# A change to a kernel

A Trainium2 kernel in Tile. Each change is traced through the code before it is run; then its result is given, and at the end why.

## The inputs

From the reference program:

~~~python
D_MODEL = 1024
BATCH = 1
SEQ = 1024
DEPTH = 1
CHUNK = 64
LEFT_CHUNKS = 8
BAND = (LEFT_CHUNKS + 1) * CHUNK
Q_BLOCK = 128
MLA_HEADS = 8
MLA_Q_RANK = 256
MLA_KV_RANK = 128
MLA_NOPE = 64
MLA_ROPE = 32
MLA_QK = MLA_NOPE + MLA_ROPE
MLA_V = 64
ROPE_THETA = 10000.0
CA_HEADS = 8
CA_HEAD_DIM = 64
REL_CLIP = 128
D_MIX = MLA_HEADS * MLA_V + CA_HEADS * CA_HEAD_DIM
D_IN = MLA_Q_RANK + MLA_KV_RANK + MLA_ROPE + 3 * CA_HEADS * CA_HEAD_DIM
D_FF = 2816
CONV_WIDTH = 3
N_MOD = 6
EPS = 1e-6
NEG_INF = -1e30
kernel_name = "hybrid_mla_chunkband_convffn_adaln"
_drawn_inputs = setup_inputs
def setup_inputs(seed: int = 0) -> dict:
    key = jax.random.key(seed)
    ks = jax.random.split(key, 24)
    f32 = jnp.float32
    def nrm(k, shape, fan_in):
        return jax.random.normal(k, shape, f32) * (fan_in ** -0.5)
    def gain(k, shape):
        return 1.0 + 0.05 * jax.random.normal(k, shape, f32)
    L = DEPTH
    x = jax.random.normal(ks[0], (BATCH, SEQ, D_MODEL), f32)
    c = jax.random.normal(ks[1], (BATCH, D_MODEL), f32)
    offsets = jax.random.randint(ks[2], (BATCH, 1), 0, 4096, dtype=jnp.int32)
    positions = (offsets + jnp.arange(SEQ, dtype=jnp.int32)[None, :]).astype(jnp.int32)
    return {
        "x": x,
        "c": c,
        "positions": positions,
        "w_ada": nrm(ks[3], (L, D_MODEL, N_MOD * D_MODEL), D_MODEL),
        "b_ada": 0.02 * jax.random.normal(ks[4], (L, N_MOD * D_MODEL), f32),
        "g_attn_norm": gain(ks[5], (L, D_MODEL)),
        "w_in": nrm(ks[6], (L, D_MODEL, D_IN), D_MODEL),
        "g_q_latent": gain(ks[7], (L, MLA_Q_RANK)),
        "g_kv_latent": gain(ks[8], (L, MLA_KV_RANK)),
        "w_q_up": nrm(ks[9], (L, MLA_Q_RANK, MLA_HEADS * MLA_QK), MLA_Q_RANK),
        "w_kv_up": nrm(ks[10], (L, MLA_KV_RANK, MLA_HEADS * (MLA_NOPE + MLA_V)), MLA_KV_RANK),
        "g_mla_q": gain(ks[11], (L, MLA_QK)),
        "g_mla_k": gain(ks[12], (L, MLA_QK)),
        "g_ca_q": gain(ks[13], (L, CA_HEAD_DIM)),
        "g_ca_k": gain(ks[14], (L, CA_HEAD_DIM)),
        "rel_bias": 0.5 * jax.random.normal(ks[15], (L, CA_HEADS, 2 * REL_CLIP + 1), f32),
        "w_out": nrm(ks[16], (L, D_MIX, D_MODEL), D_MIX),
        "g_mlp_norm": gain(ks[17], (L, D_MODEL)),
        "w_up": nrm(ks[18], (L, D_MODEL, 2 * D_FF), D_MODEL),
        "conv_w": nrm(ks[19], (L, CONV_WIDTH, 2 * D_FF), CONV_WIDTH),
        "conv_b": 0.02 * jax.random.normal(ks[20], (L, 2 * D_FF), f32),
        "w_down": nrm(ks[21], (L, D_FF, D_MODEL), D_FF),
    }
def setup_inputs(seed=0):
    import zlib
    import numpy as np
    out = dict(_drawn_inputs(seed))
    spreads = {}
    factors = {'g_attn_norm': 8.0,
     'g_q_latent': 8.0,
     'g_kv_latent': 5.771,
     'g_mla_q': 8.0,
     'g_mla_k': 8.0,
     'g_ca_q': 8.0,
     'g_ca_k': 8.0,
     'conv_b': 18.254,
     'g_mlp_norm': 6.295}
    for name, (base, spread) in spreads.items():
        noise = np.random.default_rng([zlib.crc32(name.encode()), seed]).standard_normal(out[name].shape)
        drawn = base * np.exp(spread * noise) if base else spread * noise
        out[name] = __import__('jax').numpy.asarray(drawn.astype(out[name].dtype))
    for name, factor in factors.items():
        out[name] = (out[name] * factor).astype(out[name].dtype)
    return out
~~~

## The kernel

This version passes the check below. Parts that the changes do not touch are left out, as marked.

~~~python
import math
from contextlib import ExitStack
import numpy as np
import concourse.bacc as bacc
import concourse.bass as bass
import concourse.tile as tile
from concourse import mybir
from concourse.bass_utils import run_bass_kernel_spmd
from concourse.masks import make_identity
F32 = mybir.dt.float32
F32R = mybir.dt.float32r
F16 = mybir.dt.float16
# ... lines 13 to 16 left out
AX = mybir.AxisListType
PSUM = bass.MemoryType.PSUM
MUL, ADD, SUB, MIN, MAX = ALU.mult, ALU.add, ALU.subtract, ALU.min, ALU.max
P = 128
D = 1024
S = 1024
NT = S // P
ND = D // P
# ... lines 25 to 27 left out
BIG = 1e30
QR, KVR, ROPE, NOPE, VD = 256, 128, 32, 64, 64
QK = NOPE + ROPE
HD = 64
# ... lines 32 to 44 stand in the diff
C_RB = 159
C_CV = 167
NC_PACK = C_CV + 44 * 4
TWO_PI = 2.0 * math.pi
# ... lines 49 to 51 left out
def layer_kernel(ctx, tc, I, out):
    nc = tc.nc
    pe, act, dve, pool, sp = nc.tensor, nc.scalar, nc.vector, nc.gpsimd, nc.sync
    def f32(ap):
        return ap.bitcast(F32)
    def scale_pool(o, i, s):
        pool.tensor_scalar(o, i, s, 1.0, op0=MUL, op1=MUL)
    def hi_of(eng, o, i):
        if eng == "a":
            act.activation(o, i, AF.Copy)
        elif eng == "p":
            pool.tensor_scalar(o, i, 1.0, 0.0, op0=MUL, op1=ADD)
        else:
            dve.tensor_copy(o, i)
    def lo_of(eng, o, i, hi):
        (pool if eng == "p" else dve).tensor_tensor(o, i, f32(hi), op=SUB)
    cst = ctx.enter_context(tc.tile_pool(name="cst", bufs=1))
    dram = ctx.enter_context(tc.tile_pool(name="dram", bufs=1, space=bass.MemoryType.DRAM))
    oT_d = dram.tile([ND, P, S], F32, name="oT_d")
    part_d = dram.tile([NT, P, D], F32, name="part_d")
    ga_d = dram.tile([P, D], F32, name="ga_d")
    x1_d = dram.tile([NT, P, D], F32, name="x1_d")
    g_d = dram.tile([NF, P, S], F32, name="g_d")
    pk = cst.tile([P, NC_PACK], F32, name="pk")
    sp.dma_start(pk[:], I["pack"])
    pos_i = cst.tile([P, NT], I32, name="pos_i")
    sp.dma_start(pos_i[:], I["pos"])
    ident = cst.tile([P, P], F32, name="ident")
    make_identity(nc, ident)
    ones = cst.tile([P, P], F32, name="ones")
# ... lines 82 to 87 stand in the diff
    gk_ca = cst.tile([P, 1], F32, name="gk_ca")
    dve.scalar_tensor_tensor(gk_ca[:], pk[:, C_CAQ:C_CAQ + 1], -(HD ** -0.5),
                             pk[:, C_CAK:C_CAK + 1], op0=MUL, op1=MUL)
    gk_m = cst.tile([P, 1], F32, name="gk_m")
    dve.scalar_tensor_tensor(gk_m[:QK], pk[:QK, C_MQ:C_MQ + 1], -(QK ** -0.5),
                             pk[:QK, C_MK:C_MK + 1], op0=MUL, op1=MUL)
    dve.memset(gk_m[NOPE:QK], -(QK ** -0.5))
    def rsqrt_mean(r, ss, n, cols=None):
        sc = ss if cols is None else ss[:, cols]
        pool.tensor_scalar(sc, sc, 1.0 / n, EPS, op0=MUL, op1=ADD)
        pool.tensor_tensor(r, ss, nhalf[:].to_broadcast(list(r.shape)), op=ALU.pow)
    right = tc.tile_pool(name="hw", bufs=1, side="right")
    hw = right.__enter__()
    att_pg = tc.tile_pool(name="apg", bufs=1, side="left")
    apg = att_pg.__enter__()
# ... lines 103 to 106 left out
    psA = tc.tile_pool(name="psA", bufs=1, space=PSUM)
    ps = psA.__enter__()
    startp = tc.tile_pool(name="start", bufs=1, side="left")
    st = startp.__enter__()
    def rtile(name, shape=(P, 512), dt=F32):
        return apg.tile(list(shape), dt, name=name, tag="R", bufs=4)
    def qtile(name):
        return apg.tile([P, 512], F32, name=name, tag="sq", bufs=2)
    def atile(name):
        return apg.tile([P, 256], F32, name=name, tag="A", bufs=3)
    def pgtile(shape, dt, name):
        return apg.tile(shape, dt, name=name, tag="pg", bufs=6)
    def gemm3(pt, pairs, start=True, stop=True):
        n = len(pairs)
        for i, (sh, sl, mh, ml) in enumerate(pairs):
            pe.matmul(pt, sh, mh, start=(start and i == 0), stop=False)
            pe.matmul(pt, sh, ml, start=False, stop=False)
            pe.matmul(pt, sl, mh, start=False, stop=(stop and i == n - 1))
    trail = []
    def gemm3_f(pt, pairs, step=GSTEP):
# ... lines 127 to 135 left out
    def load_w(name, src, ncol, he="a", ssw=None):
        tiles = []
        for k in range(ND):
            if ncol <= 256:
                w = hw.tile([P, 2, 256], F32R, name=f"{name}s{k}", tag="ws", bufs=16)
                hi, lo = w[:, 0, :ncol], w[:, 1, :ncol]
            else:
                wh = hw.tile([P, 512], F32R, name=f"{name}h{k}", tag="ws", bufs=16)
                wl = hw.tile([P, 512], F32R, name=f"{name}l{k}", tag="ws", bufs=16)
                hi, lo = wh[:, :ncol], wl[:, :ncol]
# ... lines 146 to 170 left out
    csb = st.tile([P, D], F32, name="csb")
    sp.dma_start(csb[:], I["c_rep"])
    act.activation(csb[:], csb[:], AF.Silu)
    bsc = st.tile([P, ND], F32, name="bsc")
    dve.tensor_scalar(bsc[:], pk[:, C_B + 8:C_B + 16], 1.0, None, op0=ADD)
    load_ada(0)
    for t in range(NT):
        xt = xs[t]
        junk = st.tile([P, D], mybir.dt.bfloat16, name=f"xj{t}", tag="hv", bufs=2)
        act.activation(junk[:], xt[:], AF.Square, accum_out=ssx[:, t:t + 1])
# ... lines 181 to 187 stand in the diff
            return buf[cnt[0] // 4 % 6][:, cnt[0] % 4]
        def rnd(src, q):
            o = T()
            dve.tensor_scalar(o, src, q, MAGIC, op0=MUL, op1=ADD)
            dve.tensor_scalar(o, o, MAGIC, None, op0=SUB)
            return o
        def fma(n, c, b):
            o = T()
            dve.scalar_tensor_tensor(o, n, c, b, op0=MUL, op1=ADD)
            return o
        p1 = _grid(TWO_PI, 2.0 ** -9)
# ... lines 199 to 212 left out
        nm = rnd(rem, 2.0 ** -8)
        lo = fma(nm, -(2.0 ** 8), rem)
        tot = reduce(lo)
        for n, w in ((nh, 2.0 ** 20), (nm, 2.0 ** 8)):
            c = w - round(w / TWO_PI) * TWO_PI
            c1 = _grid(c, 2.0 ** -9)
# ... lines 219 to 232 left out
        for tab, c0 in ((tabq, C_RQ), (tabk, C_RK)):
# ... lines 234 to 240 left out
    def mod_transpose(src, k, h, row, pspool, psum_tag, pb, hpool, tag, tmp, nbuf, heng, leng):
        pt = pspool.tile([P, 512], F32, name=f"ht_ps{row}_{k}_{h}", tag=psum_tag, bufs=pb)
        for j in range(4):
            pe.transpose(pt[:, j * P:(j + 1) * P], src(j), ident[:])
        pg = hpool.tile([P, 2, 512], F32R, name=f"hT{row}_{k}_{h}", tag=tag, bufs=nbuf)
        a, b = modT[:, row, k:k + 1], modT[:, row + 1, k:k + 1]
        v = tmp.tile([P, 512], F32, name=f"hv{row}_{k}_{h}", tag="hv", bufs=2)
        if heng == "a":
            act.activation(pg[:, 0], pt[:], AF.Identity, scale=a, bias=b)
        act.activation(v[:], pt[:], AF.Identity, scale=a, bias=b)
        if heng != "a":
            hi_of(heng, pg[:, 0], v[:])
        lo_of(leng, pg[:, 1], v[:], pg[:, 0])
# ... lines 254 to 260 stand in the diff
        tmp = cst.tile([P, 1], F32, name=f"adat{d}", tag="adat", bufs=2)
        for i, (init, o) in enumerate(((bsc[:, d:d + 1], tmp[:]), (pk[:, C_B + d:C_B + d + 1], modT[:, 1, d:d + 1]))):
            w = wada[2 * d + i]
            dve.tensor_tensor_reduce(w[:], w[:], csb[:], 1.0, init, MUL, ADD, accum_out=o)
        dve.tensor_tensor(modT[:, 0, d:d + 1], tmp[:], pk[:, C_GA + d:C_GA + d + 1], op=MUL)
        for h in range(2):
            hT[d, h] = mod_transpose(lambda j: xs[4 * h + j][:, d * P:(d + 1) * P], d, h, 0, ps, ("T", "pv")[h], 1,
                                     hw, "hT", st, 16, "ap"[h], "pv"[h])
# ... lines 269 to 277 stand in the diff
    def pow2_scale(nm, ssw, b2, n, fac):
        t = cst.tile([P, 3, ND], F32, name=f"vs{nm}")
        dve.tensor_tensor(t[:, 0, :n], ssw, b2, op=MUL)
        pt = ps.tile([P, 512], F32, name=f"vsp{nm}", tag="mm", bufs=2)
        pe.matmul(pt[:, :n], ones[:], t[:, 0, :n], start=True, stop=True)
        dve.tensor_reduce(t[:, 1, 0:1], pt[:, :n], axis=AX.X, op=ADD)
        dve.tensor_scalar(t[:, 1, 0:1], t[:, 1, 0:1], fac, 1e-30, op0=MUL, op1=ADD)
        pool.tensor_tensor(t[:, 1, 1:2], t[:, 1, 0:1], nhalf[:], op=ALU.pow)
        ab = cst.tile([P, 2], F32, name=f"vab{nm}")
        dve.tensor_scalar(t[:, 2, 0:1].bitcast(I32), t[:, 1, 1:2].bitcast(I32), 0x7F800000, None, op0=ALU.bitwise_and)
        dve.reciprocal(t[:, 2, 1:2], t[:, 2, 0:1])
# ... lines 289 to 295 stand in the diff
    hb2 = cst.tile([P, ND], F32, name="hb2")
    dve.tensor_tensor(hb2[:], modT[:, 0, :], modT[:, 0, :], op=MUL)
    dve.scalar_tensor_tensor(hb[:], hb[:], 1.0 / D, hb2[:], op0=MUL, op1=ADD)
    gb2 = cst.tile([P, 1], F32, name="gb2")
    dve.tensor_tensor(gb2[:], pk[:, C_GKL:C_GKL + 1], pk[:, C_GKL:C_GKL + 1], op=MUL)
    def qk_norm(src_psum, nm, qn, j0):
        raw = rtile(f"raw{nm}")
        act.activation(raw[:], src_psum, AF.Copy)
        sq = qtile(f"sq{nm}")
        act.activation(sq[:], raw[:], AF.Square)
        ss = cst.tile([P, 8], F32, name=f"ss{nm}", tag="ss", bufs=4)
        r = cst.tile([P, 8], F32, name=f"r{nm}", tag="rr", bufs=4)
        dve.tensor_reduce(ss[:], sq[:].rearrange("p (a b) -> p a b", a=8), axis=AX.X, op=ADD)
        rsqrt_mean(r[:], ss[:], HD)
        pool.tensor_tensor(qn[:, j0:j0 + 2, :].rearrange("p t (a b) -> p (t a) b", a=4),
                           raw[:].rearrange("p (a b) -> p a b", a=8),
                           r[:].unsqueeze(2).to_broadcast([P, 8, HD]), op=MUL)
    def proj2(pt, t0, w, ncol):
        for i in range(2):
            h, j = divmod(t0 + i, 4)
            sl = slice(j * P, (j + 1) * P)
            yield from gemm3_f(pt[:, i * ncol:(i + 1) * ncol],
                               [(hT[k, h][:, 0, sl], hT[k, h][:, 1, sl]) + w[k] for k in range(ND)])
    qns, vts = {}, {}
    def f_qk(p):
        w = load_w(f"wq{p}_", I["w_qk"][p], 256)
        for h in range(2):
            qns[p, h] = pgtile([P, 4, 256], F32, f"qn{p}_{h}")
        for t in range(0, NT, 2):
# ... lines 325 to 330 stand in the diff
        for t in range(0, NT, 2):
# ... lines 332 to 352 stand in the diff
                acc = atile(f"aacc{m}_{n}")
                c0 = m * D + n * 256
                for k in range(ND):
                    w = atile(f"aw{m}_{n}_{k}")
                    sp.dma_start(w[:], I["w_ada"][k * P:(k + 1) * P, c0:c0 + 256])
                    if k == 0:
                        dve.tensor_scalar(acc[:], w[:], cs[:, 0:1], None, op0=MUL)
                    else:
                        dve.scalar_tensor_tensor(acc[:], w[:], cs[:, k:k + 1], acc[:], op0=MUL, op1=ADD)
# ... lines 362 to 365 left out
                pt = ps.tile([P, 512], F32, name=f"p_ada{m}_{n}", tag="mm", bufs=2)
# ... lines 367 to 380 left out
    def gate_bcast(pt, acc, c0, w, alloc):
        br = alloc(f"brow{c0}")
# ... lines 383 to 395 left out
    def f_m():
        w = load_w("wm_", I["w_m"], NM)
        lat = {}
        for t in range(NT):
            h, j = divmod(t, 4)
            sl = slice(j * P, (j + 1) * P)
            pt = ps.tile([P, 512], F32, name=f"mp_{t}", tag="mm", bufs=2)
# ... lines 403 to 407 left out
            r = cst.tile([P, 2], F32, name=f"mr_{t}", tag="rr", bufs=4)
            act.activation(sq[:, :QR], raw[:, :QR], AF.Square, accum_out=ss[:, 0:1])
            act.activation(sq[:, QR:QR + KVR], raw[:, QR:QR + KVR], AF.Square, accum_out=ss[:, 1:2])
            act.activation(sq[:, QR + KVR:NM], raw[:, QR + KVR:NM], AF.Square, accum_out=ssr[:, t:t + 1])
            pool.tensor_scalar(ss[:, 0:1], ss[:, 0:1], 1.0 / QR, EPS, op0=MUL, op1=ADD)
            rsqrt_mean(r[:], ss[:], KVR, cols=slice(1, 2))
            pool.tensor_scalar(raw[:, :QR], raw[:, :QR], r[:, 0:1], 1.0, op0=MUL, op1=MUL)
            pool.tensor_scalar(raw[:, QR:QR + KVR], raw[:, QR:QR + KVR], r[:, 1:2], 1.0, op0=MUL, op1=MUL)
            rope_apply(kr[:, t:t + 1, :], raw[:, QR + KVR:NM].unsqueeze(1), tabk, t, 1, raw[:, NM:NM + 64])
# ... lines 417 to 423 stand in the diff
                    gain = pk[:, C_GQL + b:C_GQL + b + 1]
                    act.activation(pg[:, 0], ptt[:], AF.Copy, scale=gain)
                    dve.scalar_tensor_tensor(pg[:, 1], ptt[:], gain, f32(pg[:, 0]), op0=MUL, op1=SUB)
                    latT[b, h] = pg
                    yield 436
    G = {}
    def g4(shape, dt, name):
        return G["4"].tile(shape, dt, name=name, tag="G4", bufs=8)
    def g3(shape, dt, name):
        return G["3"].tile(shape, dt, name=name, tag="G3", bufs=16)
    mq, mk, mv = {}, {}, {}
    def f_up(gr):
        if gr == 0:
            right.__exit__(None, None, None)
            for i in "4v3":
                G["cm" + i] = tc.tile_pool(name="gp" + i, bufs=1, side="right", reuse_waits="tile")
# ... lines 440 to 448 left out
        raw = qtile(f"wkr{gr}")
# ... lines 450 to 452 left out
        act.activation(junk[:, 0:256].rearrange("p (a b) -> p a b", a=4),
                       raw[:].rearrange("p (a b) -> p a b", a=4)[:, :, NOPE:], AF.Square, accum_out=ssw[:])
        vscale["m", gr] = pow2_scale(f"m{gr}", ssw[:], gb2[:], 1, float(KVR))
        sc = vscale["m", gr][0]
        wk = g4([P, 2, 512], F32R, f"wk{gr}")
        hi_of("a", wk[:, 0], raw[:])
        lo_of("p", wk[:, 1], raw[:], wk[:, 0])
        for t in range(NT):
            h, j = divmod(t, 4)
            sl = slice(j * P, (j + 1) * P)
# ... lines 463 to 469 stand in the diff
            raw = rtile(f"uqr{gr}_{t}")
            act.activation(raw[:, :384], pt[:, :384], AF.Copy)
            sq = qtile(f"usq{gr}_{t}")
            act.activation(sq[:, :384], raw[:, :384], AF.Square)
            ss = cst.tile([P, 4], F32, name=f"uss{gr}_{t}", tag="ss", bufs=4)
            r = cst.tile([P, 4], F32, name=f"ur{gr}_{t}", tag="rr", bufs=4)
            dve.tensor_reduce(ss[:], sq[:, :384].rearrange("p (a b) -> p a b", a=4), axis=AX.X, op=ADD)
            rsqrt_mean(r[:], ss[:], QK)
            q_t = mq[gr, t // 2][:, t % 2]
            dve.tensor_tensor(q_t, raw[:, :384].rearrange("p (a b) -> p a b", a=4),
                              r[:].unsqueeze(2).to_broadcast([P, 4, QK]), op=MUL)
            rope_apply(q_t[:, :, NOPE:], q_t[:, :, NOPE:], tabq, t, 4, raw[:, 0:256])
            pt = ps.tile([P, 512], F32, name=f"ku{gr}_{t}", tag="mm", bufs=2)
            yield from gemm3_f(pt[:], [(latT[2, h][:, 0, sl], latT[2, h][:, 1, sl], wk[:, 0], wk[:, 1])])
            p4 = pt[:].rearrange("p (a b) -> p a b", a=4)
# ... lines 485 to 493 stand in the diff
            r = cst.tile([P, 4], F32, name=f"kr{gr}_{t}", tag="rr", bufs=4)
            dve.tensor_reduce(ss[:], s3, axis=AX.X, op=ADD)
            pool.tensor_tensor(ss[:], ss[:], ssr[:, t:t + 1].to_broadcast([P, 4]), op=ADD)
            rsqrt_mean(r[:], ss[:], QK)
            k_t = mk[gr, t // 2][:, t % 2]
            dve.tensor_tensor(k_t[:, :, 0:NOPE], r3, r[:].unsqueeze(2).to_broadcast([P, 4, NOPE]), op=MUL)
            pool.tensor_tensor(k_t[:, :, NOPE:], kr[:, t:t + 1, :].to_broadcast([P, 4, ROPE]),
# ... lines 501 to 512 left out
    def f_oca():
        for n in range(2):
            ws = load_wo(4, n, "a", "p")
            for t in range(NT):
                lo = rtile(f"cl{t}_{n}", (P, 4, P), F32R)
                hi = rtile(f"ch{t}_{n}", (P, 4, P), F32R)
                sp.dma_start(f32(lo[:]), oT_d[4:8, :, t * P:(t + 1) * P].rearrange("k p t -> p k t"))
                hi_of("a", hi[:], f32(lo[:]))
                lo_of("p", lo[:], f32(lo[:]), hi[:])
                pt = ps.tile([P, 512], F32, name=f"oc{t}_{n}", tag="mm", bufs=2)
                yield from gemm3_f(pt[:], [(hi[:, k], lo[:, k], ws[k][:, 0], ws[k][:, 1]) for k in range(4)])
# ... lines 524 to 672 stand in the diff
               ("m", f_m()), ("up0", f_up(0)), ("up1", f_up(1)), ("oca", f_oca())]
# ... lines 674 to 682 stand in the diff
                done.add(key)
                fillers.pop(0)
                continue
            if key not in ("v0", "up0", "up1", "oca"):
                nside[0] += c
                while nside[0] > 2000:
# ... lines 689 to 692 left out
    def need(keys):
        for k in keys:
            while k not in done:
                fill_step()
                if not fillers:
                    break
    debt = [0.0]
    def pace(cost, ratio):
        debt[0] += cost * ratio
        while debt[0] > 0:
            c = fill_step()
            if c is None:
# ... lines 705 to 727 stand in the diff
    wo = [load_wo(0, n, "a", "v" if n else "p") for n in range(2)]
    att.__exit__(None, None, None)
    att_pg.__exit__(None, None, None)
    psA.__exit__(None, None, None)
    G["cm3"].__exit__(None, None, None)
    G["cmv"].__exit__(None, None, None)
# ... lines 734 to 746 left out
        pt = ps2.tile([P, 512], F32, name=f"ht_ps2_{k}_{h}", tag="hT", bufs=2)
# ... lines 748 to 752 left out
    def bpage(nm, k, v, le):
        pg = hpools[-1].tile([P, 2, 512], F32R, name=f"{nm}_{k}")
# ... lines 755 to 762 left out
    for t in range(NT):
        lo = gb.tile([P, 4, P], F32R, name=f"ol{t}", tag="ol", bufs=3)
        hi = gb.tile([P, 4, P], F32R, name=f"oh{t}", tag="oh", bufs=3)
# ... lines 766 to 770 left out
        pa = gb.tile([P, D], F32, name=f"pa{t}", tag="pa", bufs=3)
        sp.dma_start(pa[:], part_d[t])
        pt = ps2.tile([P, 1024], F32, name=f"op{t}", tag="op", bufs=3)
# ... lines 774 to 814 left out
        return mp.tile(list(shape), dt, name=name, tag=tag, bufs=MB[tag])
# ... lines 816 to 835 left out
    def product(pt, w, b):
        for k in range(4):
            sh, sl = w[:, 0, k * P:(k + 1) * P], w[:, 1, k * P:(k + 1) * P]
            pg = B[b, k]
# ... lines 840 to 849 left out
    def ff_tile(j):
        raw = []
# ... lines 852 to 856 left out
        p1, p5, p6 = (bank(n, f"{n}_{j}") for n in ("p1", "p5", "p6"))
# ... lines 858 to 919 left out
def _inputs(a):
# ... lines 921 to 929 left out
    inv = np.array([1.0, 0.5623413324356079, 0.3162277638912201, 0.17782793939113617, 0.10000000149011612,
# ... lines 931 to 933 left out
    rb = f("rel_bias")
    cw, cb = f("conv_w"), f("conv_b")
    conv = np.stack([cw[0], cw[1], cw[2], cb], 0).reshape(4, 44, P).transpose(2, 1, 0).reshape(P, 176)
    pack = np.concatenate([
        cols(a["c"][0]), cols(f("g_attn_norm")), cols(f("g_mlp_norm")), cols(f("b_ada")),
        cols(f("g_q_latent")), cols(f("g_kv_latent")),
        np.tile(f("g_ca_q"), 2)[:, None], np.tile(f("g_ca_k"), 2)[:, None],
        pad(f("g_mla_q")), pad(f("g_mla_k")), rep(inv),
        rep(f("g_mla_q")[NOPE:]), rep(f("g_mla_k")[NOPE:]), rep(rb[:, 256]), conv], axis=1)
    q, kk = np.arange(P)[:, None], np.arange(256)[None, :]
    idx = np.clip(q + P - kk, -128, 128) + 128
    w_in = f("w_in")
    ca = w_in[:, NM:].reshape(ND, P, 3, 4, 2, HD)
    qk = ca[:, :, :2].transpose(3, 1, 0, 2, 4, 5).reshape(4, P, ND, 256)
    v = ca[:, :, 2].reshape(ND, P, 2, 256).transpose(2, 1, 0, 3)
    wa = f("w_ada")
    wa_a = np.stack([wa[:, D:2 * D], wa[:, :D]], 1).reshape(D, 2, ND, P).transpose(2, 1, 3, 0)
# ... lines 951 to 957 stand in the diff
        "w_out": f("w_out"),
        "w_up": f("w_up").reshape(ND, P, 2 * NF, P).transpose(2, 1, 0, 3),
        "w_down": f("w_down"),
    }
    return {k: np.ascontiguousarray(v) for k, v in d.items()}
def build(arrays):
    nc = bacc.Bacc("TRN2", target_bir_lowering=False, num_devices=1)
    I = {k: nc.dram_tensor(k, v.shape, mybir.dt.from_np(v.dtype), kind="ExternalInput").ap()
# ... lines 966 to 976 left out
~~~

## The check

Each version is built for the chip and then run in the instruction-level simulator with its race detector on. The run must end, and the outputs must be finite and agree with the reference within bounds. A version can fail by a data race, a semaphore race, a deadlock, NaN or inf, wrong values, a read of memory that it has not written, or a refusal by the build. The simulator fills memory that was never written with NaN and refuses most reads of bytes that still belong to an earlier tile. Tile gives a tile its slot at its first write; tiles of one tag take their slots in the order in which the code first writes them, while other ready work may be reordered; a deadlock over slots is found when the kernel is built.

## Change 1, to the kernel above

~~~diff
--- before.py
+++ after.py
@@ -32,13 +32,12 @@
 NM = QR + KVR + ROPE
 GRP = 2
 GSTEP, LAG = 2, 4
-DEPTH = 3
-OFF_S, OFF_P, OFF_V = 400, 200, 200
-P_BUFS, HL_BUFS, PT_BUFS, TB = 3, 3, 3, 1
-MODE_C = "1111"
-MODE_M = "1111"
-PSCALE, VSCALE = 2.0 ** 15, 2.0 ** 14
-R_CA, R_MLA = 1.9, 0.5
+DEPTH = 2
+OFF_S, OFF_V = 400, 200
+TB = 1
+HI_ON, HL_BUFS = "pa", 3
+PSCALE, VSCALE = 2.0 ** 4, 2.0 ** 14
+R_CA, R_MLA = 1.17, 0.42
 C_C, C_GA, C_GM, C_B, C_GQL, C_GKL = 0, 8, 16, 24, 72, 74
 C_CAQ, C_CAK, C_MQ, C_MK = 75, 76, 77, 78
 C_INV, C_RQ, C_RK = 79, 95, 127
@@ -82,6 +81,8 @@
     pool.memset(ones[:], 1.0)
     nhalf = cst.tile([P, 1], F32, name="nhalf")
     pool.memset(nhalf[:], -0.5)
+    nlps = cst.tile([P, 1], F32, name="nlps")
+    pool.memset(nlps[:], -math.log(PSCALE))
     modT = cst.tile([P, 4, ND], F32, name="modT")
     cs = cst.tile([P, ND], F32, name="cs")
     act.activation(cs[:], pk[:, C_C:C_C + ND], AF.Silu)
@@ -181,7 +182,7 @@
         rsqrt_mean(rx[:, t:t + 1], ssx[:, t:t + 1], D)
         dve.tensor_scalar(xt[:], xt[:], rx[:, t:t + 1], None, op0=MUL)
     def rope_tables():
-        buf = [apg.tile([P, 4, NT, 16], F32, name=f"rt{i}", tag="v16", bufs=6) for i in range(6)]
+        buf = [st.tile([P, 4, NT, 16], F32, name=f"rt{i}") for i in range(6)]
         cnt = [-1]
         def T():
             cnt[0] += 1
@@ -254,7 +255,9 @@
         return pg
     hT = {}
     wqk = load_w("wq0_", I["w_qk"][0], 256)
-    qk0 = [ps.tile([P, 1024], F32, name=f"qk0_{i}", tag="S", bufs=2) for i in range(2)]
+    qk0s = ps.tile([P, 1024], F32, name="qk0_s", tag="S", bufs=1)
+    qk0t = [ps.tile([P, 512], F32, name=f"qk0_{i}", tag="ST", bufs=2) for i in range(2)]
+    qk0 = [qk0s[:, :512], qk0s[:, 512:], qk0t[0][:], qk0t[1][:]]
     for d in range(ND):
         if d + 1 < ND:
             load_ada(d + 1)
@@ -269,9 +272,10 @@
         for t in range(NT):
             h, j = divmod(t, 4)
             sl = slice(j * P, (j + 1) * P)
-            gemm3(qk0[h][:, j * 256:(j + 1) * 256],
+            gemm3(qk0[t // 2][:, (j % 2) * 256:(j % 2 + 1) * 256],
                   [(hT[d, h][:, 0, sl], hT[d, h][:, 1, sl]) + wqk[d]], start=(d == 0 and j % 2 == 0), stop=(d == ND - 1 and j % 2 == 1))
     startp.__exit__(None, None, None)
+    act.preload_act_table_set("natural_log_exp_and_others")
     att = tc.tile_pool(name="att", bufs=1, side="left", reuse_waits="tile")
     at = att.__enter__()
     vscale = {}
@@ -289,7 +293,7 @@
         dve.tensor_scalar(t[:, 2, 1:2], t[:, 2, 1:2], 1.0001, None, op0=MUL)
         dve.tensor_scalar(t[:, 2, 1:2].bitcast(I32), t[:, 2, 1:2].bitcast(I32), 0x7F800000, None, op0=ALU.bitwise_and)
         dve.tensor_scalar(ab[:, 0:1], t[:, 2, 0:1], VSCALE, None, op0=MUL)
-        dve.tensor_scalar(ab[:, 1:2], t[:, 2, 1:2], 1.0 / (VSCALE * PSCALE), None, op0=MUL)
+        dve.tensor_scalar(ab[:, 1:2], t[:, 2, 1:2], 1.0 / VSCALE, None, op0=MUL)
         return ab[:, 0:1], ab[:, 1:2]
     hb = cst.tile([P, ND], F32, name="hb")
     dve.tensor_tensor(hb[:], modT[:, 1, :], modT[:, 1, :], op=MUL)
@@ -325,6 +329,16 @@
             pt = ps.tile([P, 512], F32, name=f"ipq{p}_{t}", tag="mm", bufs=2)
             yield from proj2(pt, t, w, 256)
             qk_norm(pt[:], f"{p}_{t}", qns[p, t // 4], t % 4)
+    def v_tile(pl, name, tag, bufs):
+        v = pl.tile([P, 4, 2, 3, 64], F16, name=name, tag=tag, bufs=bufs)
+        pool.memset(v[:, :, 0, 1], 1.0)
+        pool.memset(v[:, :, 1, 1], 0.0)
+        return v
+    def v_set(v, x, src, sc):
+        hi, lo = v[:, x, 0, 0:3:2], v[:, x, 1, 0:3:2]
+        act.activation(hi, src, AF.Copy, scale=sc)
+        for c in range(2):
+            dve.scalar_tensor_tensor(lo[:, c], src[:, c], sc, hi[:, c], op0=MUL, op1=SUB)
     def f_v(pp):
         ssw = cst.tile([P, ND], F32, name=f"ssw{pp}")
         w = load_w(f"wv{pp}_", I["w_v"][pp], 256, ssw=ssw)
@@ -332,21 +346,19 @@
             h, j = divmod(t, 4)
             if j == 0:
                 for i in range(2):
-                    vts[2 * pp + i, h] = apg.tile([P, 4, 2, 2, 64], F16, name=f"v{2 * pp + i}_{h}", tag="v16", bufs=6)
+                    vts[2 * pp + i, h] = v_tile(at, f"v{2 * pp + i}_{h}", "v16", 6)
             pt = ps.tile([P, 512], F32, name=f"ipv{pp}_{t}", tag="mm", bufs=2)
             yield from proj2(pt, t, w, 256)
             if t == 0:
                 vscale["c", pp] = pow2_scale(f"c{pp}", ssw[:], hb[:], ND, 2.0 * D)
                 sc = vscale["c", pp][0]
             for i in range(2):
-                vt = vts[2 * pp + i, h][:, j:j + 2]
                 src = pt[:].rearrange("p (t q a b) -> p t q a b", t=2, q=2, a=2)[:, :, i]
-                act.activation(vt[:, :, :, 0, :], src, AF.Copy, scale=sc)
-                dve.scalar_tensor_tensor(vt[:, :, :, 1, :], src, sc, vt[:, :, :, 0, :], op0=MUL, op1=SUB)
+                v_set(vts[2 * pp + i, h], slice(j, j + 2), src, sc)
     for h in range(2):
         qns[0, h] = pgtile([P, 4, 256], F32, f"qn0_{h}")
         for j in range(0, 4, 2):
-            qk_norm(qk0[h][:, j * 256:(j + 2) * 256], f"0_{4 * h + j}", qns[0, h], j)
+            qk_norm(qk0[2 * h + j // 2], f"0_{4 * h + j}", qns[0, h], j)
     def f_ada():
         for m in (2, 3, 4):
             for n in range(4):
@@ -417,7 +429,7 @@
             lat[t] = raw
             if j == 3:
                 for b in range(3):
-                    ptt = ps.tile([P, 512], F32, name=f"lt_ps{h}_{b}", tag="T", bufs=TB)
+                    ptt = ps.tile([P, 512], F32, name=f"lt_ps{h}_{b}", tag="mm", bufs=2)
                     for jj in range(4):
                         pe.transpose(ptt[:, jj * P:(jj + 1) * P], lat[4 * h + jj][:, b * P:(b + 1) * P], ident[:])
                     pg = pgtile([P, 2, 512], F32R, f"latT{h}_{b}")
@@ -463,7 +475,7 @@
             if t % 2 == 0:
                 mq[gr, t // 2] = g3([P, 2, 4, QK], F32, f"qn{gr}_{t}")
                 mk[gr, t // 2] = g3([P, 2, 4, QK], F32, f"kn{gr}_{t}")
-                mv[gr, t // 2] = G["v"].tile([P, 2, 4, 2, 64], F16, name=f"vt{gr}_{t}", tag="Gv", bufs=8)
+                mv[gr, t // 2] = v_tile(G["v"], f"vt{gr}_{t}", "Gv", 8)
             pt = ps.tile([P, 512], F32, name=f"qu{gr}_{t}", tag="mm", bufs=2)
             yield from gemm3_f(pt[:, :384], [(latT[k, h][:, 0, sl], latT[k, h][:, 1, sl], wq[k][:, 0, :384], wq[k][:, 1, :384])
                                 for k in range(2)])
@@ -485,9 +497,8 @@
             raw = rtile(f"kraw{gr}_{t}")
             r3 = raw[:, :256].rearrange("p (a b) -> p a b", a=4)
             act.activation(r3, p4[:, :, 0:NOPE], AF.Copy)
-            v_t = mv[gr, t // 2][:, t % 2]
-            act.activation(v_t[:, :, 0, :], p4[:, :, NOPE:], AF.Copy, scale=sc)
-            dve.scalar_tensor_tensor(v_t[:, :, 1, :], p4[:, :, NOPE:], sc, v_t[:, :, 0, :], op0=MUL, op1=SUB)
+            v_set(mv[gr, t // 2], slice(2 * (t % 2), 2 * (t % 2) + 2),
+                  p4[:, :, NOPE:].rearrange("p (c o) b -> p c o b", c=2), sc)
             s3 = raw[:, 256:512].rearrange("p (a b) -> p a b", a=4)
             act.activation(s3, r3, AF.Square)
             ss = cst.tile([P, 4], F32, name=f"kss{gr}_{t}", tag="ss", bufs=4)
@@ -524,149 +535,210 @@
                 o = qtile(f"co{t}_{n}")
                 act.activation(o[:], pt[:], AF.Copy)
                 sp.dma_start(part_d[t][:, n * 512:(n + 1) * 512], o[:])
-    def qk_page(src, name, rows, tag, bufs, gain):
-        pt = ps.tile([P, 512], F32, name=f"{name}_ps", tag="T", bufs=TB)
+    NK, NQ = 3, 2
+    kts = [at.tile([P, 2, 512], F32R, name=f"kt{i}") for i in range(NK)]
+    qts = [at.tile([P, 2, 512], F32R, name=f"qt{i}") for i in range(NQ)]
+    identr = at.tile([P, P], F32R, name="identr")
+    dve.tensor_copy(identr[:], ident[:])
+    mk_q = at.tile([P, P], F32R, name="mk_q")
+    mk_k = at.tile([P, P], F32R, name="mk_k")
+    for m_ in (mk_q, mk_k):
+        pool.memset(f32(m_[:]), 0.0)
+    pool.memset(f32(mk_q[0:1, 0:64]), 1.0)
+    pool.memset(f32(mk_q[32:33, 64:128]), 1.0)
+    pool.memset(f32(mk_k[32:33, 0:64]), BIG)
+    mz = at.tile([P, QK + 4], F32, name="mz")
+    for x in kts:
+        pool.memset(f32(x[64:65, 1]), 1.0)
+    pool.memset(mz[:], 0.0)
+    def turned(src, rows, nm):
+        pt = ps.tile([P, 512], F32, name=f"{nm}_ps", tag="T", bufs=TB)
         for j in range(4):
             pe.transpose(pt[:rows, j * P:(j + 1) * P], src(j), ident[:])
-        pg = at.tile([P, 2, 512], F32R, name=name, tag=tag, bufs=bufs)
-        if gain is None:
-            act.activation(pg[:rows, 0], pt[:rows], AF.Copy)
-            dve.tensor_tensor(pg[:rows, 1], pt[:rows], f32(pg[:rows, 0]), op=SUB)
-        else:
-            act.activation(pg[:rows, 0], pt[:rows], AF.Copy, scale=gain)
-            dve.scalar_tensor_tensor(pg[:rows, 1], pt[:rows], gain, f32(pg[:rows, 0]), op0=MUL, op1=SUB)
-        return pg
+        return pt
+    cnt = [0]
+    biases = {}
+    kpages = {}
+    def load_bias(hd):
+        rb = pk[:, C_RB + hd:C_RB + hd + 1]
+        raw = at.tile([P, 256], F32, name=f"biasg{hd}", tag="br", bufs=1)[:]
+        sp.dma_start(raw, I["bias"][hd])
+        bg = at.tile([P, 256], F32R, name=f"bg{hd}", tag="bg", bufs=1)
+        dve.tensor_scalar(bg[:], raw, rb, -1.0, op0=SUB, op1=MUL)
+        pool.memset(f32(bg[0:64, 192:256]), BIG)
+        raw = at.tile([P, 256], F32, name=f"biast{hd}", tag="br", bufs=1)[:]
+        sp.dma_start(raw, I["bias_t"][hd])
+        dve.tensor_scalar(raw, raw, rb, -1.0, op0=SUB, op1=MUL)
+        pool.memset(raw[64:128, 0:64], BIG)
+        bt = at.tile([P, 2, 256], F32R, name=f"bt{hd}", tag="bt", bufs=1)
+        hi_of("a", bt[:, 0], raw)
+        lo_of("p", bt[:, 1], raw, bt[:, 0])
+        biases[hd] = bg, bt
     class Unit:
-        def __init__(u, nm, base, rows, pages, vst, g, band, bias, odd, dst_d, vs):
-            u.nm, u.base, u.rows, u.pages, u.vst, u.g = nm, base, rows, pages, vst, g
-            u.band, u.bias, u.odd, u.dst_d, u.vs = band, bias, odd, dst_d, vs
-            u.pt = {}
-        def scores(u, i):
-            qpg, kpgs = u.pages()
-            bias = u.bias() if u.band else None
+        def __init__(u, n, nm, g, band, odd, vst, dst_d, vs):
+            u.n, u.nm, u.g, u.band, u.odd, u.vst, u.dst_d, u.vs = n, nm, g, band, odd, vst, dst_d, vs
+            u.q = qts[n % NQ]
+            u.k = kts[n % NK]
+            kpages[nm, g] = u.k
+            u.row, u.slot = (64, 1) if band else (QK, 0)
+            order = [0, 1, 2, 3] if g == 0 else ([3, 4, 2, 5, 1, 6, 0, 7] if band else list(range(8)))
+            u.blocks = [(b, max(b, 4 * g), min(b + 4, 4 * g + 3) if band else 4 * g + 3) for b in order]
+            u.hl = {}
+            u.first = False
+        def kpage(u, b):
+            return kpages[u.nm, b // 4]
+        def guard(u, j):
+            i = 4 * u.g + j
             lo = max(0, i - 4) if u.band else 0
             n = (i - lo + 1) * P
-            nm = f"{u.nm}_{i}"
-            rsum = cst.tile([P, 1], F32, name=f"rs{nm}", tag="rsum", bufs=4)
-            ri = cst.tile([P, 1], F32, name=f"ri{nm}", tag="ri", bufs=4)
+            n0 = max(0, min(4, i + 1) - lo) * P
+            n1 = n - n0
+            c0 = 512 - n0 if n1 else 0
+            segs = [(c0, lo * P, n0, 0)] if n0 else []
+            if n1:
+                segs.append((512, max(lo, 4) * P - 512, n1, 1))
+            q = slice(j * P, (j + 1) * P)
+            rows = P if u.band else QK
             with tc.high_priority(offset=OFF_S):
-                s = ps.tile([P, 1024], F32, name=f"s{nm}", tag="S", bufs=2)
-                n0 = max(0, min(4, i + 1) - lo) * P
-                n1 = n - n0
-                c0 = 512 - n0 if n1 else 0
-                segs = [(c0, lo * P, n0, 0)] if n0 else []
-                if n1:
-                    segs.append((512, max(lo, 4) * P - 512, n1, 1))
-                q = slice((i % 4) * P, (i % 4 + 1) * P)
-                rs_ = slice(u.base, u.base + u.rows)
-                for a in range(2):
-                    for c, ko, w, kh in segs:
-                        for b in range(2 - a):
-                            last = pe.matmul(s[:, c:c + w], qpg[rs_, a, q], kpgs[kh][rs_, b, ko:ko + w],
-                                             start=(a == 0 and b == 0), stop=(a == 1))
+                s = ps.tile([P, 1024], F32, name=f"s{u.nm}_{i}", tag="S", bufs=1)
+                last = None
+                for x, (c, ko, w, kh) in enumerate(segs):
+                    last = pe.matmul(s[:, c:c + w], u.q[:rows, 0, q], kpages[u.nm, kh][:rows, 0, ko:ko + w],
+                                     start=True, stop=True)
+                if u.band:
+                    bg = biases[u.hd][0]
+                    w = min(n, 256)
+                    pc = [(c0 + n - w, 256 - w, w)] if (n1 == 0 or n1 >= 256) else \
+                        [(c0 + n - 256, 0, 128), (c0 + n - 128, 128, 128)]
+                    for c, bo, w in pc:
+                        last = pe.matmul(s[:, c:c + w], identr[:], bg[:, bo:bo + w], start=False, stop=True,
+                                         skip_group_check=True)
                 trail.append(last.ins)
-                sv = s[:, c0:c0 + n]
-                m = cst.tile([P, 1], F32, name=f"m{nm}", tag="m", bufs=4)
                 if u.band:
                     if i >= 4:
-                        dve.memset(sv[64:128, 0:64], BIG)
-                    w = min(n, 256)
-                    if n > 256:
-                        m0 = cst.tile([P, 1], F32, name=f"m0{nm}", tag="m0", bufs=4)
-                        dve.tensor_reduce(m0[:], sv[:, :n - 256], axis=AX.X, op=MIN)
-                        init = m0[:]
-                    else:
-                        init = 3e38
-                    dve.tensor_tensor_reduce(sv[:, n - w:n], sv[:, n - w:n], bias[:, 256 - w:256], 1.0, init,
-                                             ADD, MIN, accum_out=m[:])
+                        dve.memset(s[64:128, c0:c0 + 64], BIG)
                 else:
-                    dve.memset(sv[0:64, n - 64:n], BIG)
-                    dve.tensor_reduce(m[:], sv, axis=AX.X, op=MIN)
-                pieces = [(0, n)] if n <= 640 else [(0, 512), (512, n)]
-                if n <= 640:
-                    pr = at.tile([P, 640], F32, name=f"P{nm}", tag="P", bufs=P_BUFS)
+                    dve.memset(s[0:64, c0 + n - 64:c0 + n], BIG)
+                dve.tensor_reduce(mz[:, QK + j:QK + j + 1], s[:, c0:c0 + n], axis=AX.X, op=MIN)
+            return sum(w / 2.4 + 12 for _, _, w, _ in segs) + (110 if u.band else 0)
+        def mrow(u):
+            r = u.row
+            with tc.high_priority(offset=OFF_S):
+                pt = turned(lambda j: mz[:, QK + j - r:QK + j + 1], r + 1, f"mr{u.nm}_{u.g}")
+                act.activation(u.q[r:r + 1, u.slot], pt[r:r + 1], AF.Identity, scale=-1.0, bias=nlps[r:r + 1])
+            return 4 * 110
+        def st(u, x):
+            b, t0, t1 = u.blocks[x]
+            w = (t1 - t0 + 1) * P
+            kt = u.kpage(b)
+            kc = slice((b % 4) * P, (b % 4 + 1) * P)
+            qc = slice((t0 - 4 * u.g) * P, (t0 - 4 * u.g) * P + w)
+            nm = f"{u.nm}_{u.g}_{b}"
+            r = u.row
+            with tc.high_priority(offset=OFF_S):
+                if u.first and x == 0:
+                    pool.memset(f32(mk_k[32:33, 0:64]), 0.0)
+                    pool.memset(f32(mk_k[0:1, 64:128]), BIG)
+                s = ps.tile([P, 512], F32, name=f"t{nm}", tag="ST", bufs=2)
+                todo = []
+                if u.band:
+                    todo.append((0, w, kt[:, 0, kc], u.q[:, 0, qc]))
+                    todo.append((0, w, kt[:r + 1, 1, kc], u.q[:r + 1, 1, qc]))
+                    if b >= t0:
+                        bt = biases[u.hd][1]
+                        wb = min(256, w)
+                        todo += [(0, wb, identr[:], bt[:, a, :wb]) for a in range(2)]
+                    elif b + 1 >= t0:
+                        bt = biases[u.hd][1]
+                        todo += [(0, P, identr[:], bt[:, a, P:2 * P]) for a in range(2)]
+                    if t1 == b + 4:
+                        todo.append((w - P, w, mk_k[:], mk_q[:]))
                 else:
-                    pr = pgtile([P, 1024], F32, f"P{nm}")
-                act.activation(pr[:, :n], sv, AF.Exp, bias=m[:], scale=-1.0, accum_out=rsum[:, 0:1])
-            with tc.high_priority(offset=OFF_P):
-                dve.reciprocal(ri[:], rsum[:, 0:1])
-                dve.tensor_scalar(ri[:], ri[:], PSCALE, None, op0=MUL)
-                u.pt[i] = []
-                for x, (p0, p1) in enumerate(pieces):
-                    w = p1 - p0
-                    hl = at.tile([P, 1280], F16, name=f"hl{nm}_{x}", tag="HL", bufs=HL_BUFS)
-                    pp = pr[:, p0:p1]
-                    cnt[0] += 1
-                    mode = (MODE_C if u.band else MODE_M)[cnt[0] % 4]
-                    if mode == "2":
-                        scale_pool(pp, pp, ri[:])
-                        act.activation(hl[:, :w], pp, AF.Copy)
-                        pool.tensor_tensor(hl[:, w:2 * w], pp, hl[:, :w], op=SUB)
-                    else:
-                        if mode == "1":
-                            scale_pool(hl[:, :w], pp, ri[:])
-                        else:
-                            act.activation(hl[:, :w], pp, AF.Copy, scale=ri[:])
-                        dve.scalar_tensor_tensor(hl[:, w:2 * w], pp, ri[:], hl[:, :w], op0=MUL, op1=SUB)
-                    tt = at.tile([P, 10, P], F16, name=f"PT{nm}_{x}", tag="PT", bufs=PT_BUFS)
-                    sp.dma_start_transpose(tt[:, :2 * w // P, :], hl[:, :2 * w])
-                    u.pt[i].append((tt, lo + p0 // P, w // P))
-            return sum(3 * max(107, w / 2.4) for _, _, w, _ in segs)
-        def values(u, i):
-            if i % 4 == 0:
-                u.pv = ps.tile([P, 512], F32, name=f"pv{u.nm}_{u.g}", tag="pv", bufs=1)
-            c = slice((i % 4) * P, (i % 4 + 1) * P)
-            todo = [(lo + j, tt[:, h * nk + j, :]) for tt, lo, nk in u.pt[i] for j in range(nk) for h in range(2)]
+                    todo.append((0, w, kt[:r + 1, 0, kc], u.q[:r + 1, 0, qc]))
+                    todo.append((0, w, kt[:r, 0, kc], u.q[:r, 1, qc]))
+                    todo.append((0, w, kt[:r, 1, kc], u.q[:r, 0, qc]))
+                    if b >= t0:
+                        todo.append((0, P, mk_k[:], mk_q[:]))
+                todo.append(todo.pop(1))
+                for y, (c0, c1, l, m) in enumerate(todo):
+                    last = pe.matmul(s[:, c0:c1], l, m, start=(y == 0), stop=(y == len(todo) - 1))
+                trail.append(last.ins)
+                p = at.tile([P, 512], F32, name=f"p{nm}", tag="P", bufs=2)
+                act.activation(p[:, :w], s[:, :w], AF.Exp, scale=-1.0)
+                hl = at.tile([P, 2, 512], F16, name=f"hl{nm}", tag="HL", bufs=HL_BUFS)
+                cnt[0] += 1
+                if HI_ON[cnt[0] % len(HI_ON)] == "a":
+                    act.activation(hl[:, 0, :w], s[:, :w], AF.Exp, scale=-1.0)
+                else:
+                    hi_of("p", hl[:, 0, :w], p[:, :w])
+                dve.tensor_tensor(hl[:, 1, :w], p[:, :w], hl[:, 0, :w], op=SUB)
+                u.hl[x] = hl
+            return sum(max(107, (c1 - c0) / 2.4 + 12) for c0, c1, _, _ in todo)
+        def val(u, x):
+            b, t0, t1 = u.blocks[x]
+            w = (t1 - t0 + 1) * P
+            c = slice((t0 - 4 * u.g) * P, (t0 - 4 * u.g) * P + w)
+            v, y = u.vst(b)
+            w1, w2 = (v[:, y, a, u.odd:u.odd + 2].rearrange("p c b -> p (c b)") for a in range(2))
+            hl = u.hl.pop(x)
             with tc.high_priority(offset=OFF_V):
-                for x, (j, mov) in enumerate(todo):
-                    last = pe.matmul(u.pv[:, c], u.vst(j), mov, start=(x == 0), stop=(x == len(todo) - 1))
+                if x == 0:
+                    u.pv = ps.tile([P, 512], F32, name=f"pv{u.nm}_{u.g}", tag="pv", bufs=1)
+                end = x == len(u.blocks) - 1
+                pe.matmul(u.pv[:, c], w1, hl[:, 0, :w], start=(x == 0), stop=False)
+                pe.matmul(u.pv[:, c], w1, hl[:, 1, :w], start=False, stop=False)
+                last = pe.matmul(u.pv[:, c], w2, hl[:, 0, :w], start=False, stop=end)
                 trail.append(last.ins)
-                if i % 4 == 3:
-                    sb = at.tile([P, 512], F32, name=f"sb{u.nm}_{u.g}", tag="sb", bufs=1)
-                    dst = at.tile([P, 512], F32, name=f"o{u.nm}_{u.g}", tag="o", bufs=1)
+                if end:
+                    ri = at.tile([P, 512], F32, name=f"ri{u.nm}_{u.g}", tag="ri", bufs=1)
                     r0, r1 = (slice(64, 128), slice(0, 64)) if u.odd else (slice(0, 64), slice(64, 128))
-                    inv = vscale[u.vs][1]
-                    act.activation(sb[r0], u.pv[r1], AF.Copy, scale=inv[r1])
-                    dve.scalar_tensor_tensor(dst[r0], u.pv[r0], inv[r0], sb[r0], op0=MUL, op1=ADD)
-                    sp.dma_start(u.dst_d[r0, u.g * 512:(u.g + 1) * 512], dst[r0])
-            return 56 * len(todo)
-    cnt = [0]
-    biases = {}
-    def load_bias(hd):
-        b = apg.tile([P, 256], F32, name=f"bias{hd}", tag="bias", bufs=2)
-        sp.dma_start(b[:], I["bias"][hd])
-        dve.tensor_scalar(b[:], b[:], pk[:, C_RB + hd:C_RB + hd + 1], -1.0, op0=SUB, op1=MUL)
-        dve.memset(b[0:64, 192:256], BIG)
-        biases[hd] = b
-    pages = {}
-    def ca_unit(p, g, o):
+                    act.activation(ri[r0], u.pv[r1], AF.Ln)
+                    act.activation(ri[r0], ri[r0], AF.Exp, scale=-1.0)
+                    dve.scalar_tensor_tensor(ri[r0], u.pv[r0], vscale[u.vs][1][r0], ri[r0], op0=MUL, op1=MUL)
+                    sp.dma_start(u.dst_d[:, u.g * 512:(u.g + 1) * 512], ri[r0])
+            return 3 * (w / 2.4 + 3)
+    def ca_unit(n, p, o, g):
+        u = Unit(n, f"c{p}{o}", g, True, o, lambda b: (vts[p, b // 4], b % 4),
+                 oT_d[4 + p][64 * o:64 * o + 64], ("c", p // 2))
+        u.hd = 2 * p + o
         def prep():
-            if g == 0:
-                load_bias(2 * p + o)
-            if o == 0:
-                q = qk_page(lambda j: qns[p, g][:, j, 0:128], f"q{p}_{g}", P, "Q", 2, None)
-                k = qk_page(lambda j: qns[p, g][:, j, 128:256], f"k{p}_{g}", P, "K", 3, gk_ca[:])
-                pages["c", p, g] = (q, k)
-        u = Unit(f"c{p}{o}", 64 * o, 64,
-                 lambda: (pages["c", p, g][0], [pages["c", p, i][1] for i in range(g + 1)]),
-                 lambda j: vts[p, j // 4][:, j % 4, o].rearrange("p a b -> p (a b)"),
-                 g, True, lambda: biases[2 * p + o], o, oT_d[4 + p], ("c", p // 2))
+            with tc.high_priority(offset=OFF_S):
+                if g == 0:
+                    load_bias(u.hd)
+                qn = qns[p, g]
+                head = lambda off: lambda j: qn[:, j, off + 64 * o:off + 64 * o + 64]
+                pt = turned(head(0), 64, f"q{p}{o}_{g}")
+                act.activation(u.q[0:64, 0], pt[0:64], AF.Copy)
+                act.activation(u.q[64:128, 0], pt[0:64], AF.Copy)
+                dve.tensor_tensor(u.q[0:64, 1], pt[0:64], f32(u.q[0:64, 0]), op=SUB)
+                pt = turned(head(128), 64, f"k{p}{o}_{g}")
+                gk = gk_ca[0:64]
+                act.activation(u.k[0:64, 0], pt[0:64], AF.Copy, scale=gk)
+                hi_of("p", u.k[0:64, 1], f32(u.k[0:64, 0]))
+                dve.scalar_tensor_tensor(u.k[64:128, 0], pt[0:64], gk, f32(u.k[0:64, 0]), op0=MUL, op1=SUB)
+            return 8 * 110
         u.prep = prep
         u.need = [f"qk{p}"] if p else []
         u.needv = [f"v{p // 2}"]
         return u
-    def mla_unit(gr, hh, g):
-        o = hh % 2
+    def mla_unit(n, gr, hh, g):
+        u = Unit(n, f"m{gr}{hh}", g, False, hh % 2,
+                 lambda b: (mv[gr, b // 2], 2 * (b % 2) + hh // 2),
+                 oT_d[2 * gr + hh // 2][64 * (hh % 2):64 * (hh % 2) + 64], ("m", gr))
         def prep():
-            q = qk_page(lambda j: mq[gr, (4 * g + j) // 2][:, j % 2, hh, :], f"mq{gr}{hh}_{g}", QK, "Q", 2, None)
-            k = qk_page(lambda j: mk[gr, (4 * g + j) // 2][:, j % 2, hh, :], f"mk{gr}{hh}_{g}", QK, "K", 3, gk_m[:QK])
-            pages[gr, hh, g] = (q, k)
-        u = Unit(f"m{gr}{hh}", 0, QK,
-                 lambda: (pages[gr, hh, g][0], [pages[gr, hh, i][1] for i in range(g + 1)]),
-                 lambda j: mv[gr, j // 2][:, j % 2, hh].rearrange("p a b -> p (a b)"),
-                 g, False, None, o, oT_d[2 * gr + hh // 2], ("m", gr))
+            with tc.high_priority(offset=OFF_S):
+                pt = turned(lambda j: mq[gr, (4 * g + j) // 2][:, j % 2, hh, :], QK, f"mq{gr}{hh}_{g}")
+                act.activation(u.q[:QK, 0], pt[:QK], AF.Copy)
+                dve.tensor_tensor(u.q[:QK, 1], pt[:QK], f32(u.q[:QK, 0]), op=SUB)
+                pt = turned(lambda j: mk[gr, (4 * g + j) // 2][:, j % 2, hh, :], QK, f"mk{gr}{hh}_{g}")
+                if gr == 0 and hh < 2:
+                    pool.memset(f32(u.k[QK:QK + 1, 0]), 1.0)
+                act.activation(u.k[:QK, 0], pt[:QK], AF.Copy, scale=gk_m[:QK])
+                dve.scalar_tensor_tensor(u.k[:QK, 1], pt[:QK], gk_m[:QK], f32(u.k[:QK, 0]), op0=MUL, op1=SUB)
+            return 8 * 110
         u.prep = prep
-        u.need = [f"up{gr}"] if g == 0 else ["up1"]
+        u.first = gr == hh == g == 0
+        u.need = [f"up{gr}"]
         u.needv = []
         return u
     fillers = [("v0", f_v(0)), ("qk1", f_qk(1)), ("qk2", f_qk(2)), ("v1", f_v(1)), ("qk3", f_qk(3)),
@@ -674,9 +746,12 @@
     done = set()
     side = [f_ada()]
     nside = [0]
+    ca_done = []
     def fill_step():
         while fillers:
             key, gen = fillers[0]
+            if key == "oca" and not ca_done:
+                return None
             try:
                 c = next(gen)
             except StopIteration:
@@ -705,23 +780,44 @@
                 debt[0] = 0.0
                 return
             debt[0] -= c
-    units = [ca_unit(p, g, o) for p in range(4) for g in range(2) for o in range(2)]
-    units += [mla_unit(gr, hh, g) for gr in range(2) for hh in range(4) for g in range(2)]
-    tiles = [(u, i) for u in units for i in range(4 * u.g, 4 * u.g + 4)]
+    specs = [(ca_unit, p, o, g) for p in range(4) for o in range(2) for g in range(2)]
+    specs += [(mla_unit, gr, hh, g) for gr in range(2) for hh in range(4) for g in range(2)]
+    units = [f(n, *x) for n, (f, *x) in enumerate(specs)]
+    U = len(units)
+    late = []
+    def ready(u):
+        need(u.need)
+        return u.prep()
+    def value():
+        u, x = late.pop(0)
+        if x == 0:
+            need(u.needv)
+        return u.val(x)
     for _ in range(16):
         fill_step()
-    for n in range(len(tiles) + DEPTH):
-        if n < len(tiles):
-            u, i = tiles[n]
-            if i % 4 == 0:
-                need(u.need)
-                u.prep()
-            pace(u.scores(i), R_CA if u.band else R_MLA)
-        if n >= DEPTH:
-            u, i = tiles[n - DEPTH]
-            if i % 4 == 0:
-                need(u.needv)
-            pace(u.values(i), R_CA if u.band else R_MLA)
+    ready(units[0])
+    for j in range(4):
+        units[0].guard(j)
+    units[0].mrow()
+    for n, u in enumerate(units):
+        tasks = []
+        if n + 1 < U:
+            v = units[n + 1]
+            tasks += [lambda v=v: ready(v)] + [lambda j=j, v=v: v.guard(j) for j in range(4)] + [v.mrow]
+        nb = len(u.blocks)
+        ratio = R_CA if u.band else R_MLA
+        for x in range(nb):
+            cost = u.st(x)
+            late.append((u, x))
+            if len(late) > DEPTH:
+                cost += value()
+            if not late[0][0].band:
+                ca_done.append(1)
+            while len(tasks) > 6 * (nb - 1 - x) // nb:
+                cost += tasks.pop(0)()
+            pace(cost, ratio)
+    while late:
+        pace(value(), R_MLA)
     need(["oca"])
     for _ in side[0]:
         pass
@@ -951,7 +1047,7 @@
     d = {
         "c_rep": rep(a["c"][0]), "pack": pack, "pos": np.ascontiguousarray(a["positions"][0].reshape(NT, P).T),
         "x": a["x"][0], "w_ada": wa, "b_ada": a["b_ada"],
-        "bias": rb[:, idx],
+        "bias": rb[:, idx], "bias_t": rb[:, np.clip(kk - q, -128, 128) + 128],
         "w_qk": qk, "w_v": v, "w_ada_a": wa_a, "w_m": w_in[:, :NM].reshape(ND, P, NM).transpose(1, 0, 2),
         "w_qu": f("w_q_up").reshape(2, P, 2, 384).transpose(2, 1, 0, 3),
         "w_kvu": f("w_kv_up").reshape(P, 2, 512).transpose(1, 0, 2),
~~~

### Trace

1. Hunks in diff order.
 - Constants: `DEPTH=2`, `PSCALE=2**4`, `HL_BUFS=3`.
 - New `nlps` [P,1].
 - `rope_tables` buffers move from `apg` tag `v16` to `st`.
 - `qk0` becomes one two-bank `S` tile and two one-bank `ST` tiles, with new start columns.
 - An activation table set is preloaded, and `PSCALE` leaves the inverse scale.
 - V tiles become [P,4,2,3,64] F16 with a middle slot of ones or zeros. They are written by `v_set`, for CA from `at` and for MLA from `G["v"]`.
 - Latent transposes use `mm`.
 - `Unit` is rewritten: fixed `kts`, `qts`, `mz` and masks; `guard`, `mrow`, transposed `st`, `val`.
 - `oca` is gated by `ca_done`, the driver loop is new, and input `bias_t` is added.

2. PSUM banks: `T` 1, `S` 1x2, `ST` 2x1, `mm` 2, `pv` 1, so 8 of 8. In the start phase, `qk0[t // 2]` with offset `(j % 2) * 256` gives tokens 0,1 bank 0 and tokens 6,7 bank 3. `start` falls on even j only, so each bank is cleared once at d=0 and the odd half finds clear bits. This holds.

3. SBUF. Removed: `v16` 12288, `bias` 2048, old P/HL/PT 23040, sb and o 4096, Q and K 20480, together 61952 B. Added in `at`: kts 12288, qts 8192, identr and masks 1536, mz about 416, v16 18432, br/bg/bt 4096, P 4096, HL 6144, ri 2048, together 57248 B. On the right, `Gv` grows from 8x2048 to 8x3072, +8192 B. The net is about +3.5 KB, less some 500 B of per-row statistics in `cst`. G pools are then 32768+24576+49152 = 106496 B and `apg` tags 39936 B, so with `at` 203680 B. The usable space is about 208 KiB, leaving about 9100 B for `cst` and the tiles of lines 103 to 106. Visible `cst` is about 4 KB. The tables there are not printed; at a plausible 5 KB the sum only just fits. The total cannot be closed.

4. V layout. Is `lo[:, c]` an index on the wrong axis? `lo` is [P,2,2,64] with axis 1 the block; `src[:, c]` indexes the same axis, so both are [P,2,64]. For MLA, heads `(c o)` land at y = 2*(t%2)+c and slot 0 or 2; the unit reads `2 * (b % 2) + hh // 2` with `odd = hh % 2`. Even heads take slots 0:2 (v, ones), odd heads 1:3 (ones, v). The memsets write slot 1, so every read byte has a writer.

5. Page rotation. Unit n+1's `prep` writes kts[(n+1)%3] while unit n reads kts[n%3] and, for g=1, kts[(n-1)%3]: three different pages. qts[(n+1)%2] last served unit n-1, whose `st` calls are all earlier in the code. For MLA the ones row k[96,0] is written for units 16 to 19, pages 1,2,0,1, so all three pages get it. For CA, `x[64:65, 1]` is set once and CA preps write only rows 0:64 of slot 1.

6. Guard columns. i=3: n=512, c0=0, bias at 256:512. i=4: n0=512, n1=128, and two bias pieces at 384 and 512 keep to their banks. i=5: c0=128, piece 512:768. i=7: c0=384, end 1024. Each bias matmul has `start=False` over columns just written, so it adds. MLA reads rows :96 only and masks `n - 64:n` for the first half of the queries.

7. `mrow`: for r=64 the transpose takes mz columns 32+j..96+j, for r=96 columns j..96+j; row r is the minimum of tile j. All columns are memset or reduced before. The row holds -m - ln16, so `Exp` with scale -1 of s - m - ln16 gives 16*exp(m-s). Rounding of the row is common to numerator and denominator. Can F16 overflow? It needs a guard error above ln(65504/16), about 8.3; the scores reach some hundreds, and dropping a low part leaves a small fraction of one. It cannot.

8. `st` sums. CA: slot 0 is (k_hi+k_lo)·q_hi, slot 1 rows 0:65 is k_hi·q_lo plus the row. MLA: three products plus row 96. The first and last matmuls both span 0:w after `todo.append(todo.pop(1))`. Masks: for t=b+4 the second query half loses the first key half, which is mk_k[32,0:64] against mk_q[32,64:128]. On the diagonal `raw[64:128, 0:64]` is BIG; for MLA mk_k[0,64:128] takes over after the `u.first` memsets, following all CA `st` calls. `bias_t` uses query minus key, matching `idx`; g=1, b=3 takes P:2P. The products with BIG are with 0 or 1, so no inf arises.

9. `val`: is the first block full width? g=0 b=0 covers 0..3; band g=1 b=3 covers 4..7; MLA g=1 b=0 covers 4..7. So `start` clears and writes all 512 columns, and later partial blocks add. The result is pv*inv*exp(-ln(sum)); PSCALE is in both and cancels, so its removal from `ab` is right. The sum is near 16 or more, so `Ln` is finite.

10. Slots. HL: `late` holds three at most, then `value()` pops one, matching three buffers. `bt` has one buffer, and at unit 1, x=0, the tasks pop `ready(unit 2)`, so `load_bias(1)` precedes later reads of head 0's `bt`. Is this a cycle? The new write waits for unit 1's remaining `st` calls; these need ST, P, HL and pv, none of which waits for unit 2. Only the `st` calls of units 2 and 3 need the new `bt`. It delays but does not lock. `br` is held by `biast` meanwhile, and the next user is head 2.

11. `pg`: six slots, and the six latT pages need all qn pages released, the last by prep of unit 15. `need(["up0"])` is reached in unit 16's `ready`, later in code; CA preps use `T`, not `mm`, so `ptt` waiting in `mm` blocks no CA unit. `v16`: the seventh tile needs a p=0 tile, freed by units 0 to 3, which use nothing of v1.

12. `oca` reads `oT_d[4:8]`; `ca_done` fills only when `late[0]` is an MLA unit, so all CA stores are already in the code. `late` holds at least one element there. `need(["oca"])` comes after the loop.

13. Operands: `u.k[64:128, 0]` output with both inputs at partition 0; single rows start at 0, 32, 64, 96. Pool touches only SBUF. DVE takes one PSUM tensor each time. `preload_act_table_set` and unrounded memsets into F32R tiles rest on the builder and are not decided by printed lines.

14. No fault was found. The riskiest access is the single `bt` buffer reallocated under unit 1's reads, closed by the independence of unit 1's `st` from unit 2. The leftover doubt is SBUF space. The forecast is a pass, with a build refusal as the next possibility.

Verdict before the run: it passes the check (chance of passing: 73 in 100).

### Result

The version passed the check. It also gave the right result on a Trainium2 chip.

## Why change 1 passed

A near version produced NaN or inf:

~~~text
NonfiniteError: oT_d_60 has 8192 nan elements, 12.5%
~~~

From that version to this one:

~~~diff
--- before.py
+++ after.py
@@ -38,5 +38,5 @@
 HI_ON, HL_BUFS = "pa", 3
 PSCALE, VSCALE = 2.0 ** 4, 2.0 ** 14
-R_CA, R_MLA = 1.35, 0.45
+R_CA, R_MLA = 1.17, 0.42
 C_C, C_GA, C_GM, C_B, C_GQL, C_GKL = 0, 8, 16, 24, 72, 74
 C_CAQ, C_CAK, C_MQ, C_MK = 75, 76, 77, 78
@@ -747,7 +747,10 @@
     side = [f_ada()]
     nside = [0]
+    ca_done = []
     def fill_step():
         while fillers:
             key, gen = fillers[0]
+            if key == "oca" and not ca_done:
+                return None
             try:
                 c = next(gen)
@@ -809,4 +812,6 @@
             if len(late) > DEPTH:
                 cost += value()
+            if not late[0][0].band:
+                ca_done.append(1)
             while len(tasks) > 6 * (nb - 1 - x) // nb:
                 cost += tasks.pop(0)()
~~~

`f_oca` loads `oT_d[4:8, :, t * P:(t + 1) * P]`, the DRAM rows that the CA units store in `val`. Tile can only order that load after stores already traced. If the filler generates it earlier, no dependency on the later store exists. This rule comes from the code and Tile's access tracking.

One such load covers 4 x 128 x 128 = 65536 elements. The message's 8192, or 12.5%, is 64 x 128: one head's 64 rows over one 128-column tile. The missing store is therefore one CA unit's, likely that of unit 15 (`p=3, o=1, g=1`). The message names neither the unit nor the load.

The near version lacks `if key == "oca" and not ca_done`, and its larger `R_CA` and `R_MLA` use up fillers sooner. Values lag `st` through `late`, so `oca` could start while a CA unit's final `val` was still pending.

Here `ca_done.append(1)` runs only when `late[0]` is an MLA entry. `late` is first in, first out, so every CA `val` and its `sp.dma_start(u.dst_d...)` is then in the code. The lowered ratios alone give no such guarantee; that combination was not run. `need(["oca"])` comes after the loop and after `late` is drained, so the gate cannot hold it forever.

The trace in hindsight. Step 12 decided it, closing exactly the hazard of the near version: "all CA stores are already in the code". Step 14 named the single `bt` buffer as the riskiest access instead. 

Recounted: 61952 B removed, 57248 B added in `at`, 8192 B on `Gv`, 203680 B in the G pools, the `apg` tags and `at`, about 9100 B left.

Step 3's "plausible 5 KB" was a guess over left-out lines; the build settles that space suffices. Step 7's "the scores reach some hundreds" was also a guess; the pass shows no overflow on these inputs. The builder doubts in step 13, the table preload and the memsets into F32R tiles, are settled by the build and the chip run, as is the `bt` slot doubt of step 10.

To carry over. When a paced filler generator reads a part of a DRAM tile that other, lagged code stores, check that every store to the part a load reads is traced before that load by an explicit gate, and not merely by pacing ratios.
